# A change to a kernel

A Trainium2 kernel in Tile. Each change is traced through the code before it is run; then its result is given, and at the end why.

## The inputs

From the reference program:

~~~python
D_MODEL = 1024
BATCH = 1
SEQ = 1024
DEPTH = 1
CTX_LEN = 256
GRID_W = 64
D_CONV = 1024
CONV_W = 3
N_HEADS = 8
DK = 64
DV = 128
D_MLSTM = N_HEADS * DV
D_FF = 4 * D_MODEL
CHUNK = 128
N_DIR = 2
N_BRANCH = 2
EPS = 1e-6
STATE_SPLITS = (N_HEADS * DK, D_MLSTM, N_DIR * N_HEADS, N_DIR * N_HEADS)
REST_SPLITS = (N_HEADS * DK, D_MLSTM, D_CONV, D_CONV, D_CONV, N_BRANCH * D_MODEL)
COL_SPLITS = STATE_SPLITS + REST_SPLITS
D_IN = sum(COL_SPLITS)
N_STATE_COLS = sum(STATE_SPLITS)
COL_OFFSETS = tuple(np.cumsum(COL_SPLITS)[:-1].tolist())
STATE_OFFSETS = tuple(np.cumsum(STATE_SPLITS)[:-1].tolist())
F_GATE_OFFSET = N_HEADS * DK + D_MLSTM + N_DIR * N_HEADS
kernel_name = "hybrid_conv_mlstm_prefix_dit"
_drawn_inputs = setup_inputs
def setup_inputs(seed: int = 0) -> dict:
    key = jax.random.key(seed)
    ks = jax.random.split(key, 20)
    def nrm(k, shape, s):
        return jax.random.normal(k, shape, jnp.float32) * s
    b_in = nrm(ks[7], (DEPTH, D_IN), 0.02)
    b_in = b_in.at[:, F_GATE_OFFSET:F_GATE_OFFSET + N_DIR * N_HEADS].add(
        jnp.tile(jnp.linspace(3.0, 6.0, N_HEADS), N_DIR))
    return {
        "x": nrm(ks[0], (BATCH, SEQ, D_MODEL), 1.0),
        "c": nrm(ks[1], (BATCH, D_MODEL), 1.0),
        "ctx": nrm(ks[2], (BATCH, CTX_LEN, D_MODEL), 1.0),
        "c_ctx": nrm(ks[3], (D_MODEL,), 1.0),
        "w_mod": nrm(ks[4], (DEPTH, D_MODEL, 6 * D_MODEL), 0.5 * D_MODEL ** -0.5),
        "b_mod": nrm(ks[5], (DEPTH, 6 * D_MODEL), 0.02),
        "norm1_w": 1.0 + nrm(ks[6], (DEPTH, D_MODEL), 0.02),
        "w_in": nrm(ks[8], (DEPTH, D_MODEL, D_IN), D_MODEL ** -0.5),
        "b_in": b_in,
        "conv_w": nrm(ks[9], (DEPTH, CONV_W, D_CONV), 0.5),
        "mlstm_norm_w": 1.0 + nrm(ks[10], (DEPTH, D_MLSTM), 0.02),
        "w_conv_out": nrm(ks[11], (DEPTH, D_CONV, D_MODEL), D_CONV ** -0.5),
        "w_mlstm_out": nrm(ks[12], (DEPTH, D_MLSTM, D_MODEL), D_MLSTM ** -0.5),
        "w_out": nrm(ks[13], (DEPTH, D_MODEL, D_MODEL), D_MODEL ** -0.5),
        "norm2_w": 1.0 + nrm(ks[14], (DEPTH, D_MODEL), 0.02),
        "w_ff1": nrm(ks[15], (DEPTH, D_MODEL, D_FF), D_MODEL ** -0.5),
        "w_ff2": nrm(ks[16], (DEPTH, D_FF, D_MODEL), D_FF ** -0.5),
        "final_norm_w": 1.0 + nrm(ks[17], (D_MODEL,), 0.02),
    }
def setup_inputs(seed=0):
    import zlib
    import numpy as np
    out = dict(_drawn_inputs(seed))
    spreads = {}
    factors = {'ctx': 24.792,
     'c_ctx': 27.344,
     'norm1_w': 6.798,
     'mlstm_norm_w': 64.0,
     'norm2_w': 48.784,
     'final_norm_w': 8.045,
     'w_mlstm_out': 3.082}
    for name, (base, spread) in spreads.items():
        noise = np.random.default_rng([zlib.crc32(name.encode()), seed]).standard_normal(out[name].shape)
        drawn = base * np.exp(spread * noise) if base else spread * noise
        out[name] = __import__('jax').numpy.asarray(drawn.astype(out[name].dtype))
    for name, factor in factors.items():
        out[name] = (out[name] * factor).astype(out[name].dtype)
    return out
~~~

## The kernel

This version passes the check below. Parts that the changes do not touch are left out, as marked.

~~~python
from contextlib import ExitStack
import concourse.bass as bass
import concourse.tile as tile
from concourse import mybir
from concourse._compat import with_exitstack
F32 = mybir.dt.float32
F32R = mybir.dt.float32r
AF = mybir.ActivationFunctionType
ALU = mybir.AluOpType
PSUM = bass.MemoryType.PSUM
P = 128
D = 1024
KT = 8
T = 1024
TT = 8
NCTX = 2
H = 8
NF = 32
EPS = 1e-6
NPG = 37
NPG2 = 4
PUMP = 1300.0
F32N = (1, 2, 3, 4, 5, 8)
LO_G = (1, 4, 5, 6, 9, 11, 12, 15)
ORDER = (
# ... lines 26 to 32 left out
MOD_RATE = 0.16
YC = 448
U_K, U_Q, U_O, U_X, U_GC, U_GB, U_MA, U_MB = 0, 4, 8, 16, 24, 32, 40, 48
NUNIT = 56
COLS = {}
# ... lines 38 to 41 left out
NCOL = _off
CST = {}
# ... lines 44 to 49 left out
NCST = _off
@with_exitstack
def tile_block(ctx: ExitStack, tc: tile.TileContext, x, cx, w_mod1, w_mod, w_v0, w_v, w_unit, w_conv, w_mls, w_o, w_f1, w_f2, cols_d, rows_d, cst_d, out):
# ... lines 53 to 55 left out
        def __init__(self, e):
            self.e = e
        def __getattr__(self, name):
            f = getattr(self.e, name)
            def call(*a, **kw):
                i = f(*a, **kw)
                if pinned[0]:
                    tc.keep_in_program_order(i)
                return i
            return call
    V, A, G, PE, SY = Engine(nc.vector), Engine(nc.scalar), Engine(nc.gpsimd), Engine(nc.tensor), nc.sync
    cpool = ctx.enter_context(tc.tile_pool(name="cpool", bufs=1))
    dpool = ctx.enter_context(tc.tile_pool(name="dpool", bufs=1, space=bass.MemoryType.DRAM))
    pg = ctx.enter_context(tc.tile_pool(name="pg", bufs=NPG))
    ws = ctx.enter_context(tc.tile_pool(name="ws", bufs=2))
    def store(dst, src):
        nc.gpsimd.dma_start(dst, src)
    def dma(dst, src, pin=True):
        i = SY.dma_start(dst, src)
        if pin:
            tc.keep_in_program_order(i)
    uid = [0]
    def nm(s):
        uid[0] += 1
        return f"{s}_{uid[0]}"
    def page(shape, dt=F32, name="pg"):
        return pg.tile(shape, dt, tag="pg", name=nm(name))
    def half(name):
        return ws.tile([P, 512], F32, tag="half", name=nm(name), bufs=4)
    cols = cpool.tile([P, NCOL], F32, name="cols")
    cst0 = cpool.tile([P, NCST0], F32, name="cst0")
    cst1 = page([P, NCST - NCST0], name="cst1")
    def col(name, i=0, n=1):
        o = COLS[name][0] + i
        return cols[:, o : o + n]
    def C(name):
        o, n = CST[name]
        if o < NCST0:
            return cst0[:, o : o + n]
        return cst1[:, o - NCST0 : o - NCST0 + n]
    ident, flip = C("ident"), C("flip")
    mask = C("mask").rearrange("p (d t) -> p d t", d=2)
    def split(src, hi, lo, eng_hi=None, eng_lo=None, pin=False):
        p, pinned[0] = pinned[0], pinned[0] or pin
        V.tensor_copy(hi, src) if eng_hi is V else A.activation(hi, src, AF.Copy)
        (eng_lo or G).tensor_tensor(lo, src, hi.bitcast(F32), op=ALU.subtract)
        pinned[0] = p
    def load_w_now(src, eng_lo=None, eng_hi=None):
        n = 1024
        st = ws.tile([P, n], F32, tag="wst", name=nm("wst"))
        dma(st, src, pin=False)
        hi = ws.tile([P, n], F32R, tag="whi", name=nm("whi"))
        lo = ws.tile([P, n], F32R, tag="wlo", name=nm("wlo"))
        split(st, hi, lo, eng_hi, eng_lo)
        return hi, lo
    stream, ready = [], []
    def fetch(n=1):
        while stream and len(ready) < n:
            ready.append(load_w_now(*stream.pop(0)))
    def take():
        fetch(1)
        w = ready.pop(0)
        fetch(1)
        return w
    pumps = []
    credit = [0.0]
    def pump_one():
        while pumps:
            try:
                next(pumps[0])
                return
            except StopIteration:
                pumps.pop(0)
    def pump(ns):
        credit[0] += ns
        while credit[0] >= PUMP:
            credit[0] -= PUMP
            pump_one()
    def keep(f):
        def call(*a, **kw):
            p, pinned[0] = pinned[0], True
            f(*a, **kw)
            pinned[0] = p
        return call
    def drain():
        while pumps:
            pump_one()
    dma(cols, cols_d)
    ps_es = ExitStack()
    wm = ps_es.enter_context(tc.tile_pool(name="wm", bufs=2))
    psg = ctx.enter_context(tc.tile_pool(name="psg", bufs=3, space=PSUM))
    psm = ps_es.enter_context(tc.tile_pool(name="psm", bufs=1, space=PSUM))
    psg2, turn = [], [0]
    def bank(tag="g"):
        if tag == "g":
            pool = psg
            if psg2:
                pool = (psg, psg2[0])[turn[0] % 8 > 2]
                turn[0] += 1
            return pool.tile([P, 512], F32, tag="g", name=nm("psg"))
        return psm.tile([P, 512], F32, tag=tag, name=nm("ps" + tag), bufs=2 if tag == "o" else 1)
    sig = cpool.tile([P, 16], F32, name="sig")
    A.activation(sig, col("c2", 0, 16), AF.Sigmoid)
    sil = cpool.tile([P, 8, 2], F32, name="sil")
    V.tensor_tensor(sil, col("c2", 0, 16).rearrange("p (v k) -> p k v", v=2), sig.rearrange("p (v k) -> p k v", v=2), op=ALU.mult)
    silr = cpool.tile([P, 8, 4], F32R, name="silr")
    V.tensor_copy(silr[:, :, 0:2], sil)
    V.tensor_tensor(silr[:, :, 2:4], sil, silr[:, :, 0:2].bitcast(F32), op=ALU.subtract)
    sil4 = cpool.tile([P, 8, 4], F32, name="sil4")
    V.memset(sil4, 0.0)
    V.tensor_copy(sil4[:, :, 0:2], sil)
    eps_c = cpool.tile([P, 1], F32, name="eps_c")
# ... lines 168 to 170 left out
    def wide(st, eng_hi=None, eng_lo=None):
        hi, lo = page([P, 1024], F32R, "whi"), page([P, 1024], F32R, "wlo")
        split(st, hi, lo, eng_hi, eng_lo, pin=True)
        return hi, lo
    def load_wide(src, **kw):
        st = page([P, 1024], name="wst")
        dma(st, src)
        return wide(st, **kw)
    def load_wide_s(src, **kw):
        st = ws.tile([P, 1024], F32, tag="wst", name=nm("wst"))
        dma(st, src)
        return wide(st, **kw)
    dma(cst0, cst_d[:, :NCST0])
    def rstd_of(xt, scratch):
        ss = ws.tile([P, 1], F32, tag="ss", name=nm("ss"))
        keep(A.activation)(scratch, xt, AF.Square, accum_out=ss)
        sd = ws.tile([P, 1], F32, tag="sd", name=nm("sd"))
        A.activation(sd, ss, AF.Sqrt, bias=eps_c, scale=1.0 / D)
        rs = ws.tile([P, 1], F32, tag="rs", name=nm("rs"))
        V.reciprocal(rs, sd)
        return rs
    def transposed(tiles, k):
        b = bank(("m0", "o", "m1", "o")[k % 4])
        for j, t in enumerate(tiles):
            PE.transpose(b[:, j * P : (j + 1) * P], xs[t][:, k * P : (k + 1) * P], ident)
        return b[:, : len(tiles) * P]
    comb = ws.tile([4, 2], F32, tag="comb", name="comb", bufs=1)
# ... lines 198 to 200 left out
    mod1 = cpool.tile([P, 2, 2, 8], F32, name="mod1")
    bmod1 = col("bmod", 0, 16).rearrange("p (s k) -> p s k", s=2)
    def mod_load(n):
        w = page([P, 1024], name="wmod")
        dma(w, w_mod1[n // 2, n % 2])
        if n in F32N:
            return [(sil4, w)]
        hi, lo = [page([P, 1024], F32R, t_) if n % 2 else ws.tile([P, 1024], F32R, tag=t_, name=nm(t_)) for t_ in ("whi", "wlo")]
        A.activation(hi, w, AF.Copy)
        lows["o", n] = lambda: (G if n in LO_G else V).tensor_tensor(lo, w, hi.bitcast(F32), op=ALU.subtract)
        return [(silr, hi), (silr, lo)]
    def mod_rows(k):
        b = bank("o")[0:4, 0:256]
        for n in (2 * k, 2 * k + 1):
            ops = loads.pop(n)
            for j in range(4):
                for i, (a, w_) in enumerate(ops):
                    PE.matmul(b, a[:, 4 * (n % 2) + j, :], w_[:, j * 256 : j * 256 + 256], start=n % 2 == 0 and j == 0 and i == 0, stop=n % 2 == 1 and j == 3 and i == len(ops) - 1)
        return b
    def mod_cols(k, r):
        for s_ in range(2):
            PE.matmul(mcol[:, 4 * k + 2 * s_ : 4 * k + 2 * s_ + 2], r[:, s_ * P : (s_ + 1) * P], comb, start=True, stop=True)
        V.tensor_tensor(mod1[:, :, :, k], mcol[:, 4 * k : 4 * k + 4].rearrange("p (s v) -> p v s", s=2), bmod1[:, :, k][:, None, :].to_broadcast([P, 2, 2]), op=ALU.add)
        V.tensor_scalar(mod1[:, :, 1, k], mod1[:, :, 1, k], 1.0, col("n1", k), op0=ALU.add, op1=ALU.mult)
    hh_ = [page([P, T], F32R, "hh") for _ in range(KT)]
    hl_ = [page([P, T], F32R, "hl") for _ in range(KT)]
    def modulate(src, hi, sh, sc, i, keep=None):
        tmp = keep if keep is not None else half("mtmp")[:, : src.free_size()]
        if i % 2 and keep is None:
            A.activation(tmp, src, AF.Identity, bias=sh, scale=sc)
        else:
            V.tensor_scalar(tmp, src, sc, sh, op0=ALU.mult, op1=ALU.add)
        if hi is not None:
            A.activation(hi, tmp, AF.Copy)
        return tmp
    def modulate_split(src, hi, lo, sh, sc, i, keep=None):
        tmp = modulate(src, hi, sh, sc, i, keep)
        if hi is not None:
            (G if i % 2 else V).tensor_tensor(lo, tmp, hi.bitcast(F32), op=ALU.subtract)
    def cs_(k):
        return slice((k % 4) * 256, (k % 4) * 256 + 256)
    PASS = ((0, 0), (0, 1), (1, 0))
    def gemm_unit(w, act, rate=1.0):
        o = [bank(), bank()]
        for hf in range(2):
            for k in range(KT):
                for i, (a, b) in enumerate(PASS):
                    PE.matmul(o[hf], w[a][:, k * P : (k + 1) * P], act[b][k][:, hf * 512 : hf * 512 + 512], start=k == 0 and i == 0, stop=k == KT - 1 and i == 2)
                pump(650 * rate)
        return o
    hT = (hh_, hl_)
    def gemm_k(w, act, hf, o, k):
        for i, (a, b) in enumerate(PASS):
            for w_, o_ in zip(w, o):
                PE.matmul(o_, w_[a][:, k * P : (k + 1) * P], act[b][k][:, hf * 512 : hf * 512 + 512], start=k == 0 and i == 0, stop=k == KT - 1 and i == 2)
    def gemm_half(w, act, hf, o):
        for k in range(KT):
            gemm_k(w, act, hf, o, k)
    kb8 = cpool.tile([P, 4], F32, name="kb8")
    V.tensor_scalar(kb8, col("unit_b", U_K, 4), 0.125, None, op0=ALU.mult)
    def evac_k(p, kT, o, hf):
        A.activation(kT[:, hf * 512 : hf * 512 + 512], o, AF.Identity, bias=kb8[:, p : p + 1], scale=0.125)
    def evac_q(p, q2, o, hf):
        for hh in range(2):
            for dd in range(2):
                A.activation(
                    q2[hf][dd * 64 : dd * 64 + 64, hh, :], o[hh * 64 : hh * 64 + 64, :],
                    AF.Identity, bias=col("unit_b", U_Q + p)[hh * 64 : hh * 64 + 64, :],
                )
# ... lines 270 to 272 left out
    gb = wm.tile([P, 32], F32, name="gb", bufs=1)
    dma(gb, rows_d[0:1, 1024:1056].to_broadcast([P, 32]))
    gz = wm.tile([P, 2, 160], F32, tag="e", name="gz", bufs=3)
    def v_out(p):
        vb = wm.tile([P, 256], F32, tag="vb", name=nm("vb"), bufs=1)
        dma(vb, rows_d[0:1, p * 256 : p * 256 + 256].to_broadcast([P, 256]), pin=p == 0)
        va = [page([P, 2, 4, 129], name="va") for _ in range(2)]
        vc = wm.tile([P, 2, 2, 129], F32, tag="vc", name=nm("vc"), bufs=1)
        for t_ in (*va, vc):
            G.memset(t_[:, :, :, 128:129], 1.0)
        return va, vc, vb
    def load_v0(i):
        kn = min(3, KT - 3 * i)
        st = ws.tile([P, 1024], F32, tag="wst", name=nm("v0s"))[:, :864].rearrange("p (k n) -> p k n", n=288)
        dma(st[:, :kn, :], w_v0[:, 3 * i : 3 * i + kn, :])
        hi, lo = [ws.tile([P, 3, 288], F32R, tag=t_, name=nm(t_)) if i < 2 else page([P, 3, 288], F32R, t_) for t_ in ("whi", "wlo")]
        A.activation(hi[:, :kn, :], st[:, :kn, :], AF.Copy)
        lows["b", i] = lambda: V.tensor_tensor(lo[:, :kn, :], st[:, :kn, :], hi[:, :kn, :].bitcast(F32), op=ALU.subtract)
        return [(hi[:, k, :], lo[:, k, :]) for k in range(kn)]
    def begin_v(p):
        wts = []
        fetch(2)
        for _ in range(2):
            hi, lo = [w.rearrange("p (k n) -> p k n", n=256) for w in ready.pop(0)]
            wts += [(hi[:, k, :], lo[:, k, :]) for k in range(4)]
            fetch(1)
        return *v_out(p), wts, 256
# ... lines 300 to 313 left out
    def chunk_out(p, c, vs, o):
        va, vc, vb, _, _ = vs
        dst = va[c // 4][:, :, c % 4, 0:128] if c < 8 else vc[:, :, c - 8, 0:128]
        V.tensor_tensor(dst, o[:, 0:256].rearrange("p (h v) -> p h v", h=2), vb.rearrange("p (h v) -> p h v", h=2), op=ALU.add)
        if p == 0:
            for i in range(2):
                gd_ = (gz[:, i, 0:128].rearrange("p (d c h) -> p d c h", d=2, c=8)[:, :, c] if c < 8 else gz[:, i, 128:160].rearrange("p (d c h) -> p d c h", d=2, c=2)[:, :, c - 8])
                s_ = slice(i * 16, i * 16 + 16)
                V.tensor_tensor(gd_, o[:, 256 + i * 16 : 272 + i * 16].rearrange("p (d h) -> p d h", d=2), gb[:, s_].rearrange("p (d h) -> p d h", d=2), op=ALU.add)
    def proj_v(p):
        vs = begin_v(p)
        for c in (8, 9, 0, 1, 2, 3, 4, 5, 6, 7):
            chunk_out(p, c, vs, chunk_v(p, c, vs))
            if c == 5:
                fetch(1)
        return vs[:2]
# ... lines 330 to 344 left out
    def proj_q(p):
        q2 = [page([P, 2, 512], name="q2") for _ in range(2)]
        o = gemm_unit(take(), hT)
        for hf in range(2):
            evac_q(p, q2, o[hf], hf)
        return q2
    gt = {n_: cpool.tile([P, 160 if n_ == "a" else 128], F32, name="gt_" + n_) for n_ in ("a", "wk", "gd")}
    ga = gt["a"]
    gv = {n_: t_[:, 0:128].rearrange("p (d c h) -> p d c h", d=2, c=8) for n_, t_ in gt.items()}
    wkc = cpool.tile([P, 2, 2, 8], F32, name="wkc")
    md = cpool.tile([P, 8, 8], F32, name="md")
    hsT = [None] * H
    nmd = dpool.tile([2, P, P], F32, name="nmd")
    nmv = nmd.rearrange("i (d c h) t -> i d c h t", d=2, c=8)
    def gates():
        IF = cst1[:, 0:256]
# ... lines 361 to 364 left out
        def small(n):
            i = next(i for i in range(3) if used[i] + n <= 1024)
            used[i] += n
            return sm[i][:, used[i] - n : used[i]]
# ... lines 369 to 409 left out
        at = small(128)
# ... lines 411 to 466 left out
    wqz = [wm.tile([P, 2, 2, 128], F32, name=f"wqz{i}", bufs=1) for i in range(2)]
    for t_ in wqz:
        G.memset(t_, 0.0)
    def mlstm(p, va, vc, kT, kcT, q2):
        h0 = 2 * p
        cs = [page([P, 2, 4, 129], name="cs") for _ in range(2)]
        def C_(t, c):
            return t[c // 4][:, :, c % 4, :]
        def weighted_k(src, wk):
            kt_ = bank("u")
            PE.transpose(kt_[:, 0:128], src, ident)
            kw = wm.tile([P, 2, 2, 64], F32, tag="kw", name=nm("kw"))
            V.tensor_tensor(
                kw, kt_[:, 0:128].rearrange("p (h k) -> p h k", h=2)[:, :, None, :].to_broadcast([P, 2, 2, 64]),
                wk.rearrange("p d h -> p h d")[:, :, :, None].to_broadcast([P, 2, 2, 64]), op=ALU.mult)
            return kw.rearrange("p h d k -> p h (d k)")
# ... lines 483 to 501 left out
        def prep(c):
            e = wm.tile([P, 2, 2, 128], F32, tag="e", name=nm("e"), bufs=3)
            dma(e, nmv[0, :, c, h0 : h0 + 2, :].unsqueeze(0).to_broadcast([P, 2, 2, 128]), pin=False)
            w = wm.tile([P, 2, 128], F32, tag="w", name=nm("w"))
# ... lines 506 to 516 left out
        def scores(c, e):
            sd = []
            for hh in range(2):
                lo_ = slice(hh * 64, hh * 64 + 64)
                mt = bank(("m0", "m1")[hh])
                PE.matmul(mt[:, 0:128], kT[lo_, c * P : (c + 1) * P], q2[c // 4][lo_, hh, (c % 4) * P : (c % 4) * P + P], start=True, stop=True)
                sdt = wm.tile([P, 2, 128], F32, tag="sdt", name=nm("sdt"), bufs=3)
                keep(V.tensor_tensor)(sdt, mt[:, None, 0:128].to_broadcast([P, 2, 128]), e[:, :, hh], op=ALU.mult)
                sd.append(sdt)
            return sd
# ... lines 527 to 537 left out
        ssq = wm.tile([P, 2, 8], F32, tag="ssq", name=nm("ssq"), bufs=2)
        for c in range(8):
# ... lines 540 to 553 left out
            for hh in range(2):
                o2 = ots[hh][:, 0:258].rearrange("p (d v) -> p d v", d=2)
                dn = wm.tile([P, 2], F32, tag="dn", name=nm("dn"))
                V.tensor_tensor(dn, o2[:, :, 128], gv["gd"][:, :, c, h0 + hh], op=ALU.max)
                V.scalar_tensor_tensor(dn, o2[:, :, 128], -1.0, dn, op0=ALU.mult, op1=ALU.max)
                rcp = wm.tile([P, 2], F32, tag="rcp", name=nm("rcp"))
# ... lines 560 to 563 left out
                sq = wm.tile([P, 128], F32, tag="sq", name=nm("sq"), bufs=1)
# ... lines 565 to 586 left out
    TILES = (range(4), range(4, 8), range(8, 10))
    def feat(g, k):
        v, sl = (0, slice(g * 512, g * 512 + 512)) if g < 2 else (1, cs_(k))
        hi, lo = (hh_[k], hl_[k]) if g < 2 else (hch[k // 4], hcl[k // 4])
        return hi[:, sl], lo[:, sl], mod1[:, v, 0, k : k + 1], mod1[:, v, 1, k : k + 1]
    def load(t):
        xs[t] = page([P, D], name="x")
        dma(xs[t], x[t * P : (t + 1) * P, :] if t < 8 else cx[(t - 8) * P : (t - 7) * P, :])
    def square(t):
        xh = page([P, D], name="xh")
        ss = ws.tile([P, 1], F32, tag="ss", name=nm("ss"))
        A.activation(xh, xs[t], AF.Square, accum_out=ss)
        sd = ws.tile([P, 1], F32, tag="sd", name=nm("sd"))
        A.activation(sd, ss, AF.Sqrt, bias=eps_c, scale=1.0 / D)
        made["h", t] = xh, sd
    def hat(t):
        xh, sd = made.pop(("h", t))
        rs = ws.tile([P, 1], F32, tag="rs", name=nm("rs"))
        V.reciprocal(rs, sd)
        V.tensor_scalar(xh, xs[t], rs, None, op0=ALU.mult)
        xs[t] = xh
    def item(i):
# ... lines 609 to 630 left out
                for h_ in (hch, hcl):
                    h_ += [page([P, 1024], F32R, "hc") for _ in range(2)]
            made[op, n] = transposed(TILES[g], k)
        elif op == "u":
            hi, _, sh, sc = feat(g, k)
            made[op, n] = modulate(made.pop(("f", n)), hi, sh, sc, k)
        elif op == "j":
            hi, lo, _, _ = feat(g, k)
            (G if k % 2 else V).tensor_tensor(lo, made.pop(("u", n)), hi.bitcast(F32), op=ALU.subtract)
        elif op == "w":
            st = ws.tile([P, 1024], F32, tag="wst", name=nm("wst"))
            dma(st, w_unit[(U_K, U_Q)[n]])
            hi, lo = page([P, 1024], F32R, "whi"), page([P, 1024], F32R, "wlo")
            A.activation(hi, st, AF.Copy)
            lows["z", n] = lambda: V.tensor_tensor(lo, st, hi.bitcast(F32), op=ALU.subtract)
            wkq.append((hi, lo))
        elif op == "g":
            if k == 0:
                accs[g] = [bank(), bank()]
            gemm_k(wkq, hT, g, accs[g], k)
        elif op == "e":
            evac_k(0, kT0, accs[n][0], n)
            evac_q(0, q20, accs[n][1], n)
        elif op == "v":
            wv0.extend(load_v0(n))
        elif op == "t":
            made[op, n] = chunk_v(0, n, vs0)
        elif op == "s":
            chunk_out(0, n, vs0, made.pop(("t", n)))
        elif op == "C":
            dma(cst1, cst_d[:, NCST0:])
    pinned[0] = True
    for i in ORDER.split():
        item(i)
    pinned[0] = False
    pumps.append(gates())
    kT, kcT = proj_k(0)
    pumps.append(mlstm(0, *vs0[:2], kT, kcT, q20))
    for p in range(1, 4):
        va, vc = proj_v(p)
        kT, kcT = proj_k(p)
        q2 = proj_q(p)
        pumps.append(mlstm(p, va, vc, kT, kcT, q2))
    L, R = slice(0, 512), slice(512, 1024)
    homes = {}
    def home(n_, i, n, make, dt=F32, shape=(P, 1024)):
        if (n_, i % n) not in homes:
            homes[n_, i % n] = make(list(shape), dt, n_)
        return homes[n_, i % n]
    def leave(pre):
        for k in [k for k in homes if k[0].startswith(pre)]:
            del homes[k]
    def in_ws(shape, dt, name):
        return ws.tile(shape, dt, tag=name, name=nm(name))
    def in_mst(shape, dt, name):
        return pg2.tile(shape, dt, tag="mst", name=nm(name), bufs=1)
    def sub(o, a, b):
        V.tensor_tensor(o, a, b, op=ALU.subtract)
    def add(o, a, b):
        V.tensor_tensor(o, a, b, op=ALU.add)
    def quads(name, n):
        return [dpool.tile([n, P, w], F32, name=f"{name}{i}") for i, w in enumerate((512, 1024, 1024, 1024))]
    class Pairs:
        FACTOR = {1: ("a", 0, "B11"), 2: ("a", 4, "B21"), 3: ("s34", 4, "B22"), 4: ("d", 0, "T4"), 5: ("s12", 0, "T1"), 6: ("s12", 4, "T2"), 7: ("s34", 0, "T3")}
        def __init__(self, pre, n, rows, ops, early, e11, u4, e22, e12, e21, post):
            self.pre, self.n, self.rows, self.ops, self.early = pre, n, rows, ops, early
            self.e11, self.u4, self.e22, self.e12, self.e21, self.post = e11, u4, e22, e12, e21, post
            self.raw, self.aw, self.us, self.xb, self.wb = {}, {}, {}, {}, {}
        def home(self, n_, *a, **kw):
            return home(self.pre + n_, *a, **kw)
        def load_row(self, p, i, own=False):
            if p >= self.early:
                st = self.home("wst" if p % 2 else "wst2", i, 2, (lambda s_, d_, n_: in_ws(s_, d_, "wst")) if p % 2 else page)
            else:
                st = page([P, 1024], name="wst") if own else in_ws([P, 1024], F32, "wst")
            dma(st, self.rows(p)[i], pin=False)
            self.raw.setdefault(p, []).append(st)
        def load_pair(self, p):
            for i in range(2):
                self.load_row(p, i)
        def first_row(self, p):
            hi, lo = [self.home(t_, p, 2, lambda s_, d_, _: in_ws(s_, d_, t_), F32R) if p >= self.early else page([P, 1024], F32R, t_) for t_ in ("whi", "wlo")]
            split(self.raw[p][0], hi, lo, eng_lo=V)
            self.aw[p, "a"] = hi, lo
        def second_block(self, p):
            c = self.raw[p][1]
            t = self.home("a22", p, 2, page, F32R, (P, 2, 512)) if p else page([P, 2, 512], F32R, "a22")
            split(c[:, R], t[:, 0], t[:, 1], eng_lo=V)
            self.aw[p, "d"] = t[:, 0], t[:, 1]
        def sums(self, p):
            a, c = self.raw.pop(p)
            sub(a[:, L], a[:, L], c[:, L])
            add(c[:, L], c[:, L], c[:, R])
            sub(c[:, R], c[:, R], a[:, L])
            sub(a[:, R], a[:, R], c[:, R])
            self.aw[p, "f"] = c, a
        def sums_row(self, p, i):
            n_ = ("s12", "s34")[i]
            if p == 1:
                hi, lo = in_ws([P, 1024], F32R, "whi"), in_ws([P, 1024], F32R, "wlo")
            else:
                hi, lo = [self.home(t_, i, 2, page2, F32R) for t_ in ("sh", "sl")]
            split(self.aw[p, "f"][i], hi, lo, eng_lo=V)
            self.aw[p, n_] = hi, lo
        def second_row(self, p):
            for i in range(2):
                self.sums_row(p, i)
        def product(self, p, m, o, more=False):
            n_, k0, b_ = self.FACTOR[m]
            w = self.aw[p, n_]
            for k in range(4):
                for i, (a, b) in enumerate(PASS):
                    keep(PE.matmul)(o, w[a][:, (k0 + k) * P : (k0 + k + 1) * P], self.ops[b_, k][b], start=not more and k == 0 and i == 0, stop=k == 3 and i == 2, skip_group_check=True)
        def m1(self, p):
            self.xb[p] = fbank()
            self.product(p, 1, self.xb[p])
            self.us[p] = half("u2")
            A.copy(self.us[p], self.xb[p])
        def m2(self, p):
            self.product(p, 2, self.xb[p], more=True)
            self.e11(p, self.xb.pop(p))
        def m6(self, p):
            y = fbank()
            self.product(p, 6, y)
            add(self.us[p], y, self.us[p])
        def m7(self, p):
            self.wb[p] = fbank()
            self.product(p, 7, self.wb[p])
        def m5(self, p):
            z = fbank()
            self.product(p, 5, z)
            u4 = self.u4(p)
            add(u4, z, self.us[p])
            self.e22(p, self.wb[p], u4)
        def m3(self, p):
            v = fbank()
            self.product(p, 3, v)
            self.e12(p, v)
        def m4(self, p):
            self.product(p, 4, self.wb[p], more=True)
        def end_d(self, p):
            self.e21(p, self.wb.pop(p), self.us.pop(p))
        def steady(self, p0, last=None, each=lambda p: None):
            for p in range(p0, self.n):
                n = p + 1 if p + 1 < self.n else None
                if p > self.early:
                    self.end_d(p - 1)
                self.m1(p)
                if p == self.early:
                    self.end_d(p - 1)
                self.post(p - 1)
                self.m6(p)
                each(p)
                if n:
                    self.first_row(n)
                    self.second_block(n)
                    if n + 1 < self.n:
                        self.load_pair(n + 1)
                self.m2(p)
                if n and p > self.early:
                    self.sums(n)
                if n is None and last:
                    last()
                self.m7(p)
                each(p)
                self.m5(p)
                if p == self.early:
                    self.sums(n)
                if n:
                    self.sums_row(n, 0)
                self.m3(p)
                each(p)
                if n:
                    self.sums_row(n, 1)
                self.m4(p)
    bq, aq = quads("bq", 4), quads("aq", 4)
    first_rows = {}
    def right_rows(q, j, c, d, f12, f34):
        store(q[0][j], c[:, L])
        store(q[1][j], d)
        sub(f12[:, L], c[:, R], c[:, L])
        sub(f12[:, R], d[:, R], f12[:, L])
        store(q[2][j], f12)
        sub(f34[:, L], d[:, R], c[:, R])
        sub(f34[:, R], d[:, L], f12[:, R])
        store(q[3][j], f34)
    def o_unit(h):
        o = gemm_unit(take(), hT)
        while hsT[h] is None:
            pump_one()
        r = page([P, T], name="brow")
        for hf in range(2):
            s = slice(hf * 512, hf * 512 + 512)
            sg = half("sg")
            A.activation(sg, o[hf], AF.Sigmoid, bias=col("unit_b", U_O + h))
            V.tensor_tensor(r[:, s], sg, hsT[h][:, s], op=ALU.mult)
        if h < 4:
            first_rows[h] = r
        else:
            right_rows(bq, h - 4, first_rows.pop(h - 4), r, *[page([P, T], name="bsum") for _ in range(2)])
    for h in range(H - 1):
        o_unit(h)
    drain()
    ps_es.close()
    psg2.append(ctx.enter_context(tc.tile_pool(name="psg2", bufs=5, space=PSUM)))
    pg2 = ctx.enter_context(tc.tile_pool(name="pg2", bufs=NPG2))
    def page2(shape, dt=F32, name="pg2"):
        return pg2.tile(shape, dt, tag="pg2", name=nm(name))
    m2 = cpool.tile([P, 4, 8], F32, name="m2")
    ones_c = cpool.tile([P, 2], F32, name="ones_c")
    V.memset(ones_c, 1.0)
    def mod_rest():
        acc = page([P, D], name="macc")
        st = in_mst([P, D], F32, "mst")
        for s in range(4):
            for k in range(KT):
                dma(st, w_mod[k * P : (k + 1) * P, s * D : (s + 1) * D])
                yield
                if k == 0:
                    V.tensor_scalar(acc, st, sil[:, k, 0:1], None, op0=ALU.mult)
                else:
                    V.scalar_tensor_tensor(acc, st, sil[:, k, 0:1], acc, op0=ALU.mult, op1=ALU.add)
            yield
            b = fbank()
            for k in range(KT):
                PE.matmul(b[:, 2 * k : 2 * k + 2], acc[:, k * P : (k + 1) * P], ones_c, start=True, stop=True)
            V.tensor_tensor(m2[:, s], b[:, 0 : 2 * KT : 2], col("bmod", 16 + 8 * s, 8), op=ALU.add)
            if s == 2:
                V.scalar_tensor_tensor(m2[:, 2], m2[:, 2], 1.0, col("n2", 0, 8), op0=ALU.add, op1=ALU.mult)
    def grow(s, bs):
        g = page([P, D], name="grow")
        for hf in range(2):
            for k in range(4):
                PE.transpose(bs[hf][:, k * P : (k + 1) * P], m2[:, s, 4 * hf + k : 4 * hf + k + 1].to_broadcast([P, P]), ident)
            A.copy(g[:, hf * 512 : hf * 512 + 512], bs[hf])
        return g
    GATES = [(U_MB, j) for j in range(4)] + [(U_MA, j) for j in range(4)]
    HPAIRS = GATES + [(u, j) for j in range(4) for u in (U_X, U_GC, U_GB)]
    sgd = {u: dpool.tile([KT, P, D], F32, name=f"sg{u}") for u in (U_MB, U_MA)}
    hops = {}
    for k in range(4):
        hops["B11", k] = hh_[k][:, L], hl_[k][:, L]
        hops["B21", k] = hh_[4 + k][:, L], hl_[4 + k][:, L]
        hops["B22", k] = hh_[4 + k][:, R], hl_[4 + k][:, R]
        hops["T1", k] = hh_[k][:, R], hl_[k][:, R]
    hrow, hu4 = {}, {}
    def hb(p, i):
        u, j = HPAIRS[p]
        return col("unit_b", u + j + 4 * i)
    def rows_of(p, i):
        u = HPAIRS[p][0]
        n_ = ("Ha", "Hx", "Hy")[p] if p < HE else "Hx" if u in (U_X, U_GC) or (p < len(GATES) and p % 2 == 0) else "Ha"
        return home(n_, i, 2, page)
    def times(dst, o, b):
        V.scalar_tensor_tensor(dst, o, b, dst, op0=ALU.add, op1=ALU.mult)
    def h11(p, o):
        u, c = HPAIRS[p][0], rows_of(p, 0)
        if p < len(GATES):
            A.activation(c[:, L], o, AF.Sigmoid, bias=hb(p, 0))
        elif u == U_X:
            A.activation(c[:, L], o, AF.Identity, bias=hb(p, 0))
        else:
            times(c[:, L], o, hb(p, 0))
    def hu4_(p):
        hu4[p] = half("u4") if HPAIRS[p][0] in (U_GC, U_GB) else rows_of(p, 0)[:, R]
        return hu4[p]
    def h22(p, w, u4):
        u, d = HPAIRS[p][0], rows_of(p, 1)
        if p < len(GATES):
            add(d[:, R], w, u4)
        elif u == U_X:
            V.scalar_tensor_tensor(d[:, R], w, hb(p, 1), u4, op0=ALU.add, op1=ALU.add)
        else:
            tmp = half("tmp")
            add(tmp, w, u4)
            times(d[:, R], tmp, hb(p, 1))
    def h12(p, v):
        u, j = HPAIRS[p]
        c, u4 = rows_of(p, 0), hu4.pop(p)
        if p < len(GATES):
            add(c[:, R], v, u4)
            A.activation(c[:, R], c[:, R], AF.Sigmoid, bias=hb(p, 0))
            store(sgd[u][j], c)
        elif u == U_X:
            V.scalar_tensor_tensor(c[:, R], v, hb(p, 0), u4, op0=ALU.add, op1=ALU.add)
        else:
            add(u4, v, u4)
            times(c[:, R], u4, hb(p, 0))
    def h21(p, w, u2):
        u, j = HPAIRS[p]
        d = rows_of(p, 1)
        if p < len(GATES):
            add(d[:, L], w, u2)
            A.activation(d, d, AF.Sigmoid, bias=hb(p, 1))
            store(sgd[u][j + 4], d)
        elif u == U_X:
            V.scalar_tensor_tensor(d[:, L], w, hb(p, 1), u2, op0=ALU.add, op1=ALU.add)
        else:
            add(u2, w, u2)
            times(d[:, L], u2, hb(p, 1))
    def hpost(p):
        u, j = HPAIRS[p]
        if u == U_GC:
            for i in range(2):
                x_, a, n = home("Hx", i, 2, page), home("Ha", i, 2, page), j + 4 * i
                V.tensor_scalar(a, x_, col("cw", 8 + n), None, op0=ALU.mult)
                av = a.rearrange("p (r t) -> p r t", t=64)
                xv = x_.rearrange("p (r t) -> p r t", t=64)
                V.scalar_tensor_tensor(av[:, :, 1:64], xv[:, :, 0:63], col("cw", n), av[:, :, 1:64], op0=ALU.mult, op1=ALU.add)
                V.scalar_tensor_tensor(av[:, :, 0:63], xv[:, :, 1:64], col("cw", 16 + n), av[:, :, 0:63], op0=ALU.mult, op1=ALU.add)
        elif u == U_GB:
            right_rows(aq, j, home("Ha", 0, 2, page), home("Ha", 1, 2, page), home("Hx", 0, 2, page), home("Hx", 1, 2, page))
    HE = 3
    hp = Pairs("H", len(HPAIRS), lambda p: [w_unit[HPAIRS[p][0] + HPAIRS[p][1] + 4 * i] for i in range(2)], hops, HE, h11, hu4_, h22, h12, h21, hpost)
    for i in range(2):
        hp.load_row(0, i, own=True)
    hp.first_row(0)
    hp.second_block(0)
    hp.sums(0)
    hp.second_row(0)
    for i in range(2):
        hp.load_row(1, i)
    hp.first_row(1)
    ft = {i: [page([P, 2, 512], name="ft") for _ in range(2)] for i in ("T3", "T2", "T1", "T4")}
    def f_(i, k):
        return ft[i][k // 2][:, k % 2, :]
    for i, k0, s in (("T3", 4, R), ("T1", 0, R), ("T2", 0, L), ("T4", 4, L)):
        for k in range(4):
            add(f_(i, k), hh_[k0 + k][:, s].bitcast(F32), hl_[k0 + k][:, s].bitcast(F32))
    o_unit(H - 1)
    pinned[0] = True
    fb = [bank() for _ in range(8)]
    fturn = [0]
    def fbank():
        fturn[0] += 1
        return fb[(fturn[0] - 1) % 8]
    def h_operand(i):
        for k in range(0, 4, 2):
            if i != "T1":
                hi, lo = page([P, 2, 512], F32R, "oh"), page([P, 2, 512], F32R, "ol")
            for j in range(2):
                if i != "T1":
                    hops[i, k + j] = hi[:, j, :], lo[:, j, :]
                split(f_(i, k + j), *hops[i, k + j], eng_lo=V)
    hp.load_row(2, 0, own=True)
    hp.first_row(2)
    hp.raw.pop(2)
    for p in range(HE):
        hp.m1(p)
    for k in range(4):
        sub(f_("T3", k), f_("T3", k), f_("T1", k))
    for k in range(4):
        sub(f_("T1", k), f_("T1", k), f_("T2", k))
        add(f_("T2", k), f_("T3", k), f_("T2", k))
    h_operand("T2")
    for k in range(4):
        sub(f_("T4", k), f_("T4", k), f_("T2", k))
    hp.second_block(1)
    hp.sums(1)
    hp.sums_row(1, 0)
    for p in range(HE):
        hp.m2(p)
    for i in range(2):
        hp.load_row(2, i)
    h_operand("T3")
    hp.m6(0)
    hp.sums_row(1, 1)
    hp.m6(1)
    hp.m7(0)
    h_operand("T1")
    hp.m7(1)
    hp.m5(0)
    h_operand("T4")
    hp.m5(1)
    hp.second_block(2)
    hp.sums(2)
    hp.sums_row(2, 0)
    hp.m3(0)
    hp.sums_row(2, 1)
    hp.load_pair(3)
    hp.m3(1)
    hp.m4(0)
    hp.end_d(0)
    hp.m4(1)
    hp.end_d(1)
    hp.m6(2)
    hp.m7(2)
    hp.m5(2)
    hp.first_row(3)
    hp.second_block(3)
    hp.sums(3)
    hp.sums_row(3, 0)
    hp.m3(2)
    hp.load_pair(4)
    hp.sums_row(3, 1)
    hp.m4(2)
    pumps.append(mod_rest())
    def each(p):
        if p > HE:
            pump_one()
        if p == len(HPAIRS) - 2:
            drain()
    AHEAD = 3
    ORDER7 = (1, 6, 2, 7, 5, 4, 3)
    RIGHT = {1: (0, 0), 2: (1, 0), 3: (1, 1), 4: (3, 1), 5: (2, 0), 6: (2, 1), 7: (3, 0)}
    gemms = [(w_mls, bq, U_MB), (w_conv, aq, U_MA)]
    gsteps = [(g, m, k) for g in range(2) for m in ORDER7 for k in range(4)]
    gst, gmade = {}, {}
    def ring(n_, i, dt, n=4):
        return home("2" + n_, i, n, lambda s_, d_, _: (in_ws if i % n < 2 else page)(s_, d_, n_), dt)
    def gw(k, i):
        return home(f"Gw{i}", k, 4, page)
    def g_gather(i):
        g, m, k = gsteps[i]
        w, q, _ = gemms[g]
        a, b = gw(k, 0), gw(k, 1)
        if m == 1:
            dma(a, w[k * P : (k + 1) * P, :])
        elif m == 6:
            dma(b, w[(4 + k) * P : (5 + k) * P, :])
        st = ring("wst", i, F32, 6)
        t_, h_ = RIGHT[m]
        dma(st[:, R], q[t_][k][:, h_ * 512 : h_ * 512 + 512])
        l_ = {1: a[:, L], 6: st[:, L], 2: b[:, L], 7: a[:, L], 5: a[:, R], 4: b[:, R], 3: b[:, L]}[m]
        if m == 6:
            sub(a[:, L], a[:, L], a[:, R])
            sub(st[:, L], b[:, R], a[:, L])
        elif m == 7:
            sub(b[:, L], b[:, L], b[:, R])
            add(b[:, L], b[:, L], a[:, L])
        elif m == 5:
            add(a[:, R], a[:, R], b[:, R])
        gst[i] = l_, st[:, R]
    def g_prepare(i):
        hi, lo = ring("whi", i, F32R), ring("wlo", i, F32R)
        for src, s in zip(gst.pop(i), (L, R)):
            split(src, hi[:, s], lo[:, s], eng_lo=V)
        gmade[i] = hi, lo
    def g_first():
        for i in range(AHEAD):
            g_gather(i)
            g_prepare(i)
        g_gather(AHEAD)
    hp.steady(HE, g_first, each)
    hp.end_d(len(HPAIRS) - 1)
    c_ = fturn[0] % 8
    sets = [fb[(c_ + i) % 8] for i in range(4)], [fb[(c_ + 4 + i) % 8] for i in range(4)]
    gate = {}
    t2 = [None] * KT
    Mp = {}
    def gated(g, n, s, first):
        t = gate[g, n][:, s]
        st_ = [first] if first else []
        if g:
            st_.append(lambda: add(t2[n][:, s], t2[n][:, s], t))
        return st_
    def joined(hf, n):
        if (hf, n // 2) not in Mp:
            Mp[hf, n // 2] = page([P, 2, 512], F32R, "Mh"), page([P, 2, 512], F32R, "Ml")
        hi, lo = Mp[hf, n // 2]
        split(t2[n][:, hf * 512 : hf * 512 + 512], hi[:, n % 2], lo[:, n % 2], eng_lo=V)
    def mul(o, a, b):
        V.tensor_tensor(o, a, b, op=ALU.mult)
    def block(n_, j, pool=page):
        return home(n_, j // 2, 2, pool, F32, (P, 2, 512))[:, j % 2, :]
    for hf in range(2):
        stream += [(w_o[h_, q], V) for h_ in range(2) for q in range(4)]
    later = []
    for i, (g, m, k) in enumerate(gsteps):
        if i + AHEAD + 1 < len(gsteps):
            g_gather(i + AHEAD + 1)
        if i + AHEAD < len(gsteps):
            g_prepare(i + AHEAD)
        X = sets[(g + ORDER7.index(m)) % 2]
        ab = gmade.pop(i)
        for j in range(4):
            for n_, (a, b) in enumerate(PASS):
                keep(PE.matmul)(X[j], ab[a][:, j * P : (j + 1) * P], ab[b][:, R], start=m not in (2, 4) and k == 0 and n_ == 0, stop=k == 3 and n_ == 2, skip_group_check=True)
        if m == 1:
            if i == 0:
                hpost(len(HPAIRS) - 1)
                leave("H")
            for n in range(2 * k, 2 * k + 2):
                gate[g, n] = page([P, D], name="gate")
                dma(gate[g, n], sgd[gemms[g][2]][n])
                if g == 0:
                    t2[n] = gate[g, n]
        for _ in range(-(-len(later) // (4 - k))):
            later.pop(0)()
        if i == len(gsteps) - 3:
            fetch(1)
        if k < 3:
            continue
        U2, V22 = [[block(n_, j, page2) for j in range(4)] for n_ in ("Gu2", "Gv")]
        for j in range(4):
            if m == 1:
                A.copy(U2[j], X[j])
            elif m == 6:
                later.append(lambda j=j, X=X: add(U2[j], X[j], U2[j]))
            elif m == 2:
                later += gated(g, j, L, lambda j=j, X=X, g=g: mul(gate[g, j][:, L], X[j], gate[g, j][:, L]))
            elif m == 7:
                later.append(lambda j=j, X=X: add(V22[j], X[j], U2[j]))
            elif m == 5:
                U4 = [half("u4") for _ in range(4)] if j == 0 else U4
                later.append(lambda j=j, X=X, U4=U4: add(U4[j], X[j], U2[j]))
                later.append(lambda j=j, X=X: add(V22[j], X[j], V22[j]))
            elif m == 4:
                later.append(lambda j=j, X=X: add(U2[j], X[j], U2[j]))
            elif m == 3:
                later.append(lambda j=j, X=X, U4=U4: add(U4[j], X[j], U4[j]))
        if m == 2 and g:
            later += [lambda n=n: joined(0, n) for n in range(4)]
        if m == 5:
            for j in range(4):
                later += gated(g, 4 + j, R, lambda j=j, g=g: mul(gate[g, 4 + j][:, R], V22[j], gate[g, 4 + j][:, R]))
        elif m == 4:
            for j in range(4):
                later += gated(g, 4 + j, L, lambda j=j, g=g: mul(gate[g, 4 + j][:, L], U2[j], gate[g, 4 + j][:, L]))
            if g:
                later += [lambda n=n: joined(0, n) for n in range(4, KT)]
        elif m == 3:
            for j in range(4):
                later += gated(g, j, R, lambda j=j, g=g, U4=U4: mul(gate[g, j][:, R], U4[j], gate[g, j][:, R]))
    later += [lambda n=n: joined(1, n) for n in range(KT)]
    leave("G")
    leave("2")
    fturn[0] = 0
    fb = sets[0] + sets[1]
    pinned[0] = False
    g1 = []
    x1 = [None] * TT
    x1s = dpool.tile([TT, P, D], F32, name="x1s")
# ... lines 1164 to 1166 left out
    def feat2(fs, k):
        return fs[k // 2][:, k % 2, :]
    def part(i, k):
        return ops[i, k]
    def operand(i, src, later=False, **kw):
        todo = []
        for k in range(0, 4, 2):
            hi, lo = page([P, 2, 512], F32R, "oh"), page([P, 2, 512], F32R, "ol")
            for j in range(2):
                ops[i, k + j] = hi[:, j, :], lo[:, j, :]
                todo.append(lambda k=k, j=j: split(src(k + j), *part(i, k + j), eng_lo=V, **({n: e[j] for n, e in kw.items()})))
                if not later:
                    todo.pop(0)()
        return todo
# ... lines 1181 to 1198 left out
    def norm2(tg):
        hats = []
        for t in range(4 * tg, 4 * tg + 4):
            xh = page([P, D], name="xh")
            rs = rstd_of(x1[t], xh)
            V.tensor_scalar(xh, x1[t], rs, None, op0=ALU.mult)
            hats.append(xh)
            store(x1s[t], x1[t])
        return hats
    def h2_feature(hats, fs, k, b, e=None):
        for j, xh in enumerate(hats):
            PE.transpose(b[:, j * P : (j + 1) * P], xh[:, k * P : (k + 1) * P], ident)
        sh, sc = m2[:, 1, k : k + 1], m2[:, 2, k : k + 1]
        if k >= 4 or e is A:
            A.activation(feat2(fs, k), b, AF.Identity, bias=sh, scale=sc)
        else:
            V.tensor_scalar(feat2(fs, k), b, sc, sh, op0=ALU.mult, op1=ALU.add)
    def load_x1(tg):
        for t in range(4 * tg, 4 * tg + 4):
            x1[t] = page2([P, D], name="x1") if t < NPG2 else page([P, D], name="x1")
            dma(x1[t], x[t * P : (t + 1) * P, :])
    NP = NF // 2
# ... lines 1221 to 1223 left out
    def f11(p, o):
        fc[p] = home("Ffc", p, 2, page) if p >= fe else page([P, 1024], name="fc")
        A.activation(fc[p][:, L], o, AF.Relu)
    def f22(p, w, u4):
        fd[p] = home("Ffd", 0, 1, page) if p >= fe - 1 else page([P, 1024], name="fd")
        add(fd[p][:, R], w, u4)
    def f12(p, v):
        c = fc[p]
        add(c[:, R], v, c[:, R])
        A.activation(c[:, R], c[:, R], AF.Relu)
        A.activation(c, c, AF.Square)
        store(fq[0][p], c[:, L])
    def f21(p, w, u2):
        d = fd[p]
        add(d[:, L], w, u2)
        A.activation(d, d, AF.Relu)
        A.activation(d, d, AF.Square)
        store(fq[1][p], d)
    def fpost(p):
        c, d = fc.pop(p), fd.pop(p)
        g_, h_ = (home("Ff12", 0, 1, page), home("Ff34", 0, 1, in_mst)) if p != 1 else [page([P, 1024], name="f") for _ in range(2)]
        add(g_[:, L], c[:, R], d[:, R])
        sub(g_[:, R], g_[:, L], c[:, L])
        store(fq[2][p], g_)
        sub(h_[:, L], c[:, L], c[:, R])
        sub(h_[:, R], d[:, L], g_[:, R])
        store(fq[3][p], h_)
    fp = Pairs("F", NP, lambda p: [w_f1[p], w_f1[p + NP]], ops, fe, f11, lambda p: fc[p][:, R], f22, f12, f21, fpost)
    def some(n):
        for _ in range(n):
            if later:
                later.pop(0)()
# ... lines 1256 to 1259 left out
    for i in range(2):
        fp.load_row(0, i, own=True)
    hats = norm2(0)
    out_proj(1, 0, (lambda: fp.first_row(0), lambda: fp.load_row(1, 0, own=True), lambda: fp.second_block(0), lambda: (fp.sums(0), fp.second_row(0))))
    for k in range(KT):
        h2_feature(hats, f0, k, fbank())
    fp.load_row(1, 1, own=True)
    fp.load_row(2, 0, own=True)
    out_proj(1, 1, (
        lambda: (fp.first_row(1), fp.second_block(1)),
        lambda: operand("B11", lambda k: feat2(f0, k), eng_hi=(A, V)),
        lambda: (fp.first_row(2), fp.raw.pop(2), fp.sums(1)),
        lambda: operand("B21", lambda k: feat2(f0, 4 + k), eng_hi=(A, V)),
    ))
# ... lines 1274 to 1289 left out
    for i in range(2):
        fp.load_row(2, i)
    fp.sums_row(1, 0)
    for k in range(4):
# ... lines 1294 to 1324 left out
    fp.m5(2)
    fp.first_row(3)
    fp.second_block(3)
    fp.sums(3)
# ... lines 1329 to 1334 left out
    X, Y = fb[0:4], fb[4:8]
    SRC = {1: (0, 0), 2: (1, 0), 4: (1, 1), 5: (2, 0), 6: (2, 1), 7: (3, 0), 3: (3, 1)}
    wq = {}
    def quarter(q, k, dst=None):
        if dst is None:
            if k % 2 == 0:
                wq[q, k // 2] = page([P, 2, 512], name="wq")
            dst = wq[q, k // 2][:, k % 2, :]
        r = (k + NP * (q // 2)) * P
        dma(dst, w_f2[r : r + P, (q % 2) * 512 : (q % 2) * 512 + 512])
    def wblock(q, k):
        return wq[q, k // 2][:, k % 2, :]
# ... lines 1347 to 1376 left out
    def prepare(i):
        m, k = steps[i]
        st, b = sums2.pop(i)
        hi, lo = ring("whi", i, F32R), ring("wlo", i, F32R)
        if m in (2, 7, 4):
            split(st, hi, lo, eng_lo=V)
        else:
            split(st[:, L], hi[:, L], lo[:, L], eng_lo=V)
            split(b, hi[:, R], lo[:, R], eng_lo=V)
        made2[i] = hi, lo
    def step(i, ts, o, more):
        m, k = steps[i]
        ab = made2[i]
        for j in ts:
            for n_, (a, b) in enumerate(PASS):
                keep(PE.matmul)(o[j], ab[a][:, j * P : (j + 1) * P], ab[b][:, R], start=not more and k == 0 and n_ == 0, stop=k == NP - 1 and n_ == 2, skip_group_check=True)
    CUT = 288
    last_banks = Y[2][:, :CUT], Y[3][:, : 512 - CUT]
    def last_tile(i, c):
        m, k = steps[i]
        ab = made2[i]
        cols_ = slice(512, 512 + CUT) if c == 0 else slice(512 + CUT, 1024)
        for n_, (a, b) in enumerate(PASS):
            keep(PE.matmul)(last_banks[c], ab[a][:, 3 * P : 4 * P], ab[b][:, cols_], start=k == 0 and n_ == 0, stop=k == NP - 1 and n_ == 2, skip_group_check=True)
    AHEAD = 3
    def four(name):
        t = [page2([P, 2, 512], name=name) for _ in range(2)]
        return [t[j // 2][:, j % 2, :] for j in range(4)]
    def gated_sum(t, s, o, u=None):
        tmp = []
        def first():
            tmp.append(half("ftmp"))
            V.tensor_tensor(tmp[0], o, u if u is not None else g2[:, s], op=ALU.add if u is not None else ALU.mult)
        steps_ = [first]
        if u is not None:
            steps_.append(lambda: V.tensor_tensor(tmp[0], tmp[0], g2[:, s], op=ALU.mult))
        steps_.append(lambda: V.tensor_tensor(x1[t][:, s], x1[t][:, s], tmp[0], op=ALU.add))
        return steps_
    def load_rows(ts):
        for t in ts:
            x1[t] = page([P, D], name="x1")
            dma(x1[t], x1s[t])
    def finish(t):
        y = page([P, D], name="y")
        rs = rstd_of(x1[t], y)
        V.scalar_tensor_tensor(y, x1[t], rs, fw, op0=ALU.mult, op1=ALU.mult)
        store(out[t * P : (t + 1) * P, :], y)
    def first_steps():
        for i in range(AHEAD):
            gather(i)
            prepare(i)
        gather(AHEAD)
    fp.steady(fe, first_steps)
    fp.end_d(NP - 1)
    LAST = 4
# ... lines 1432 to 1485 left out
    for j in range(4):
# ... lines 1487 to 1490 left out
        ss = ws.tile([P, 4], F32, tag="ss4", name=nm("ss4"))
# ... lines 1492 to 1511 left out
        rs = ws.tile([P, 2], F32, tag="rs2", name=nm("rs2"))
# ... lines 1513 to 1521 left out
    def units(w):
        k, n = w.shape
        return np.ascontiguousarray(w.reshape(KT, P, n // P, P).transpose(2, 1, 0, 3).reshape(n // P, P, KT * P))
    def colv(v):
        return v.reshape(-1, P).T
# ... lines 1527 to 1561 left out
    def rows128(a):
        return np.concatenate([a, np.zeros((P - a.shape[0], a.shape[1]))], axis=0)
# ... lines 1564 to 1580 left out
def kernel(**inputs):
# ... lines 1582 to 1588 left out
    for name, a in _layout({k: _np.asarray(v) for k, v in inputs.items()}).items():
        arrays[f"in_{name}_dram"] = a
        args.append(nc.dram_tensor(f"in_{name}_dram", a.shape, _mybir.dt.from_np(a.dtype), kind="ExternalInput").ap())
    args.append(nc.dram_tensor("out_0_dram", (T, D), F32, kind="ExternalOutput").ap())
# ... lines 1593 to 1597 left out
~~~

## The check

Each version is built for the chip and then run in the instruction-level simulator with its race detector on. The run must end, and the outputs must be finite and agree with the reference within bounds. A version can fail by a data race, a semaphore race, a deadlock, NaN or inf, wrong values, a read of memory that it has not written, or a refusal by the build. The simulator fills memory that was never written with NaN and refuses most reads of bytes that still belong to an earlier tile. Tile gives a tile its slot at its first write; tiles of one tag take their slots in the order in which the code first writes them, while other ready work may be reordered; a deadlock over slots is found when the kernel is built.

## Change 1, to the kernel above

~~~diff
--- before.py
+++ after.py
@@ -828,7 +828,7 @@
             first_rows[h] = r
         else:
             right_rows(bq, h - 4, first_rows.pop(h - 4), r, *[page([P, T], name="bsum") for _ in range(2)])
-    for h in range(H - 1):
+    for h in range(H - 2):
         o_unit(h)
     drain()
     ps_es.close()
@@ -948,15 +948,16 @@
     hp.second_block(0)
     hp.sums(0)
     hp.second_row(0)
-    for i in range(2):
-        hp.load_row(1, i)
-    hp.first_row(1)
     ft = {i: [page([P, 2, 512], name="ft") for _ in range(2)] for i in ("T3", "T2", "T1", "T4")}
     def f_(i, k):
         return ft[i][k // 2][:, k % 2, :]
     for i, k0, s in (("T3", 4, R), ("T1", 0, R), ("T2", 0, L), ("T4", 4, L)):
         for k in range(4):
             add(f_(i, k), hh_[k0 + k][:, s].bitcast(F32), hl_[k0 + k][:, s].bitcast(F32))
+    o_unit(H - 2)
+    for i in range(2):
+        hp.load_row(1, i)
+    hp.first_row(1)
     o_unit(H - 1)
     pinned[0] = True
     fb = [bank() for _ in range(8)]
~~~

### Trace

1. Hunks.
   - Hunk 1: `range(H - 1)` becomes `range(H - 2)`, so the loop runs h = 0..5 and unit 6 leaves the region before `drain()`.
   - Hunk 2: the three lines loading row pair 1 (`load_row(1, i)` on ws tag `wst`, `first_row(1)` on two `pg` pages) move below the `ft` additions. `o_unit(H - 2)` is inserted between them. It touches banks of tag `g`, weights in `ready`, tag `half`, three `pg` pages and `bq[..][2]`.

2. Does every unit still run once with the right partner? Units 0..3 fill `first_rows`; 4 and 5 pop 0 and 1. Unit 6 calls `right_rows(bq, 2, first_rows.pop(2), ...)` and unit 7 pops 3. All four j rows of `bq` are stored before `g_gather` reads them in `gemms`, and those are tracked DRAM tiles. The unit order 0..7 is unchanged, so successive `take()` calls return the same weights as before.

3. Is `hsT[6]` ready after the pools close? `while hsT[h] is None: pump_one()` would spin without end if no generator remained. `drain()` runs `while pumps: pump_one()` to exhaustion first. The assignment is in the left-out part of `mlstm`. However, h0 = 2p makes heads 6 and 7 one pair, and unit 7 already reads its `hsT` after `ps_es.close()`. Inside `gemm_unit`, `pump` finds `pumps` empty and returns; `mod_rest` is appended later.

4. Weight slots: tags `wst`, `whi` and `wlo` have 2 slots each.
   - `take()` in unit 5 prefetches unit 6. `take()` in unit 6 pops it and prefetches unit 7.
   - Only then do `load_row(1, 0)` and `load_row(1, 1)` claim the two `wst` slots, since p = 1 is below HE = 3 and `own` is False.
   - Had pair 1 stayed above unit 6, unit 7's staging would have queued behind rows held until `sums_row(1, ...)`. The moved lines avoid this.
   - `load_row(0, i, own=True)`, `first_row(0)` and `second_block(0)` use pages, and `second_row(0)` uses `page2`. Unit 7's `hi` and `lo` are freed by its own matmuls before `sums_row(1, 0)` needs `whi` and `wlo`. The `wst` claim order is unit 6, unit 7, row 0, row 1, as before.

5. Do the 37 `pg` slots suffice while two units are pending?
   - Before the change, at unit 7: `hh_`/`hl_` 16, `hsT[7]` and `first_rows[3]` 2, raw pair 0 2, `first_row(0)` 2, `a22` 1, `first_row(1)` 2, `ft` 8, `r` plus two `bsum` 3. The sum is 36.
   - After the change, at unit 6: 16, heads 6 and 7 with first rows 2 and 3 give 4, then 2, 2, 1, `ft` 8 and 3. The sum is also 36.
   - Unit 6 then frees `hsT[6]`, `first_rows[2]`, `r` and both sums. That leaves 31; `first_row(1)` makes 33 and unit 7 makes 36.
   - If `cst1` is still held, both versions reach 37. Those five pages are freed by unit 6's own multiplies, subtractions and stores, none of which needs a later page, so no cycle forms.

6. PSUM: `bank()` now sees `psg2` for unit 6 as well, so `turn` starts two higher.
   - Unit 6 has turns 0 and 1, both in `psg`. Unit 7 has turn 2 in `psg` and turn 3 in `psg2`.
   - `fb` takes turns 4..11: 4 to 7 give four `psg2` tiles, 8, 9 and 10 give three `psg` tiles, and 11 (mod 8 = 3) gives the fifth `psg2` tile.
   - Three plus five equals the two `bufs` counts, so all eight can be live together. Unit tiles are released by `A.activation(sg, o[hf], AF.Sigmoid, ...)`.
   - Each bank's first matmul has `start=True`, and the Trainium skill's PSUM page says that clears the bank's written bits, so stale bits from the closed `psm` do not enter the sums.

7. Operand sources: `ft` additions only read `hh_` and `hl_`, which unit 6 only reads too. Pair 1's first raw row feeds `first_row(1)` right after loading, and `m1(1)` comes later. `fbank` is not called before its definition: unit 6 uses `bank()`. Tag `half` has 4 slots and unit 6 uses two short-lived `sg`.

8. Does the bank shift disturb later code? `sets` is built from `fturn` and `fb` positions, not from pools, and `fbank` still rotates eight distinct tiles. `skip_group_check` accumulations keep their own tile.

9. Weighing: no fault was met. The riskiest new access is unit 7's bank in `psg2` followed by eight live `fb` tiles, closed by the 3 and 5 split of turns 4..11. Next is the 36-page peak, equal to the former one. The forecast is that the version builds, runs to the end and gives the same values.

Verdict before the run: it passes the check (chance of passing: 90 in 100).

### Result

The version passed the check.

## Why change 1 passed

A near version deadlocked:

~~~text
DeadlockException: Deadlock detected!
Tile wst_1002_5113 (needed by I-5114, InstDMACopy from kernel.py::74) is waiting for a slot of tag 'wst' of pool 'ws' (bufs=2); all of that tag's slots are held by wst_998_5105, wst_999_5107.
If the tiles on a line above must be live at the same time, raise bufs= for their tag or give some of them another tag.
  line 1594, in kernel: with _tile.TileContext(nc) as tc:
~~~

From that version to this one:

~~~diff
--- before.py
+++ after.py
@@ -949,8 +949,4 @@
     hp.sums(0)
     hp.second_row(0)
-    for i in range(2):
-        hp.load_row(1, i)
-    hp.first_row(1)
-    o_unit(H - 2)
     ft = {i: [page([P, 2, 512], name="ft") for _ in range(2)] for i in ("T3", "T2", "T1", "T4")}
     def f_(i, k):
@@ -959,4 +955,8 @@
         for k in range(4):
             add(f_(i, k), hh_[k0 + k][:, s].bitcast(F32), hl_[k0 + k][:, s].bitcast(F32))
+    o_unit(H - 2)
+    for i in range(2):
+        hp.load_row(1, i)
+    hp.first_row(1)
     o_unit(H - 1)
     pinned[0] = True
~~~

The weak place is tag `wst`, which has two slots. `o_unit(H - 2)` calls `take()`, which pops unit 6's ready weights and then fetches unit 7's into `wst`. Row pair 1 (`load_row(1, i)`, not `own`, 1 below HE = 3) takes both `wst` slots; they are last read by `hp.sums_row(1, 0)` and `hp.sums_row(1, 1)`, both after unit 7. Here `o_unit(H - 2)` stands above those loads, so unit 7's staging tile claims its slot first and is freed by its own split.

The near version put the loads and `first_row(1)` above unit 6. Its message fits tile by tile: `wst_998` and `wst_999` are the two rows, 1000 and 1001 are the pages of `first_row(1)`, and `wst_1002` is unit 7's fetch inside unit 6's `take()`. The rows' release likely sits behind unit 7: `sums_row(1, ...)` needs `whi` and `wlo` slots that are first written after unit 7's. The message names only the waiting tile and its holders. The rule, that tiles of one tag get slots in code order, is the stated Tile rule, and the message shows its effect. In the kernel before the change, unit 6 ran in the loop, so unit 7 was fetched before the rows.

On a chip. No chip run of this version is shown, and a pass in the simulator leaves that open.

The trace in hindsight. The forecast was right, and step 4 decided it: it described the near version's jam and the moved lines that avoid it. Step 5 is false in "raw pair 0 2": `second_row(0)` splits both rows into `page2` tiles, their last use, so they no longer count at either unit. The peak is 34, not "36"; with `cst1` held, 35, not "37"; after unit 6, 29, not "31", then 31 and 34. Step 9 repeats "36-page peak". The equality of both versions stands. Step 6's bank turns recount correctly. Step 3 rested partly on the left-out `hsT` assignment in `mlstm`; the page count assumes `hsT` tiles are pages and no other pages stay live. The pass shows for the build and simulator that `hsT[6]` is ready and that the slots suffice; it does not show the exact page count.

To carry over. When a weight-prefetching unit is moved past loads that share its staging tag, list the tag's first writes in code order, counting the prefetch for the next unit, and check that no long-held tiles fill every slot before it.
